# A change to a kernel

A Trainium2 kernel in raw Bass. Each change is traced through the code before it is run; then its result is given, and at the end why.

## The inputs

From the reference program:

~~~python
D_MODEL = 1024
BATCH = 1
SEQ = 1024
DEPTH = 1
SSM_WIDTH = 512
SSM_GROUP = 16
SSM_GROUPS = SSM_WIDTH // SSM_GROUP
SSM_STATE = 64
STEP_MIN = 0.001
STEP_MAX = 0.1
RET_HEADS = 4
RET_DK = 128
RET_DV = 256
RET_QK_WIDTH = RET_HEADS * RET_DK
RET_V_WIDTH = RET_HEADS * RET_DV
RET_CHUNK = 128
ROPE_BASE = 10000.0
D_FF = 4 * D_MODEL
EPS = 1e-6
IN_WIDTH = SSM_WIDTH + 2 * RET_QK_WIDTH + 2 * RET_V_WIDTH + 2 * D_MODEL
IN_SPLITS = (
    SSM_WIDTH,
    SSM_WIDTH + RET_QK_WIDTH,
    SSM_WIDTH + 2 * RET_QK_WIDTH,
    SSM_WIDTH + 2 * RET_QK_WIDTH + RET_V_WIDTH,
    SSM_WIDTH + 2 * RET_QK_WIDTH + 2 * RET_V_WIDTH,
    SSM_WIDTH + 2 * RET_QK_WIDTH + 2 * RET_V_WIDTH + D_MODEL,
)
kernel_name = "hybrid_s5_retention_gated_trunk"
_drawn_inputs = setup_inputs
def setup_inputs(seed: int = 0) -> dict:
    key = jax.random.key(seed)
    ks = jax.random.split(key, 24)
    f32 = jnp.float32
    nrm = lambda k, shape, scale: jax.random.normal(k, shape, f32) * scale
    G, P, C = SSM_GROUPS, SSM_STATE, SSM_GROUP
    x = jax.random.normal(ks[0], (BATCH, SEQ, D_MODEL), f32)
    w_in = nrm(ks[1], (DEPTH, D_MODEL, IN_WIDTH), D_MODEL ** -0.5)
    lam_re = -0.5 + nrm(ks[2], (DEPTH, G, P), 0.01)
    lam_im = math.pi * jnp.broadcast_to(jnp.arange(P, dtype=f32), (DEPTH, G, P)) + nrm(ks[3], (DEPTH, G, P), 0.01)
    b_re = nrm(ks[4], (DEPTH, G, P, C), (2.0 * C) ** -0.5)
    b_im = nrm(ks[5], (DEPTH, G, P, C), (2.0 * C) ** -0.5)
    c_re = nrm(ks[6], (DEPTH, G, C, P), (2.0 * P) ** -0.5)
    c_im = nrm(ks[7], (DEPTH, G, C, P), (2.0 * P) ** -0.5)
    d_skip = nrm(ks[8], (DEPTH, SSM_WIDTH), 1.0)
    log_step = jax.random.uniform(ks[9], (DEPTH, G), f32, math.log(STEP_MIN), math.log(STEP_MAX))
    w_glu = nrm(ks[10], (DEPTH, SSM_WIDTH, SSM_WIDTH), SSM_WIDTH ** -0.5)
    b_glu = nrm(ks[11], (DEPTH, SSM_WIDTH), 0.01)
    w_proj_ssm = nrm(ks[12], (DEPTH, SSM_WIDTH, D_MODEL), SSM_WIDTH ** -0.5)
    w_proj_ret = nrm(ks[13], (DEPTH, RET_V_WIDTH, D_MODEL), RET_V_WIDTH ** -0.5)
    w_out = nrm(ks[14], (DEPTH, D_MODEL, D_MODEL), D_MODEL ** -0.5)
    norm_mix = 1.0 + nrm(ks[15], (DEPTH, D_MODEL), 0.02)
    norm_mlp = 1.0 + nrm(ks[16], (DEPTH, D_MODEL), 0.02)
    w_up = nrm(ks[17], (DEPTH, D_MODEL, D_FF), D_MODEL ** -0.5)
    w_down = nrm(ks[18], (DEPTH, D_FF, D_MODEL), D_FF ** -0.5)
    norm_final = 1.0 + nrm(ks[19], (D_MODEL,), 0.02)
    return {"x": x, "w_in": w_in, "lam_re": lam_re, "lam_im": lam_im,
            "b_re": b_re, "b_im": b_im, "c_re": c_re, "c_im": c_im,
            "d_skip": d_skip, "log_step": log_step, "w_glu": w_glu, "b_glu": b_glu,
            "w_proj_ssm": w_proj_ssm, "w_proj_ret": w_proj_ret, "w_out": w_out,
            "norm_mix": norm_mix, "norm_mlp": norm_mlp, "w_up": w_up, "w_down": w_down,
            "norm_final": norm_final}
def setup_inputs(seed=0):
    import zlib
    import numpy as np
    out = dict(_drawn_inputs(seed))
    spreads = {}
    factors = {'lam_re': 64.0,
     'lam_im': 37.744,
     'b_re': 52.496,
     'b_im': 53.168,
     'c_re': 53.048,
     'c_im': 53.04,
     'log_step': 38.336,
     'b_glu': 45.957,
     'norm_mix': 3.938,
     'norm_mlp': 3.286,
     'norm_final': 8.182}
    for name, (base, spread) in spreads.items():
        noise = np.random.default_rng([zlib.crc32(name.encode()), seed]).standard_normal(out[name].shape)
        drawn = base * np.exp(spread * noise) if base else spread * noise
        out[name] = __import__('jax').numpy.asarray(drawn.astype(out[name].dtype))
    for name, factor in factors.items():
        out[name] = (out[name] * factor).astype(out[name].dtype)
    return out
~~~

## The kernel

This version passes the check below. Parts that the changes do not touch are left out, as marked.

~~~python
from contextlib import ExitStack
import concourse.bass as bass
from concourse import mybir
F32 = mybir.dt.float32
F32R = mybir.dt.float32r
BF16 = mybir.dt.bfloat16
I32 = mybir.dt.int32
ALU = mybir.AluOpType
ACT = mybir.ActivationFunctionType
P = 128
SEQ = 1024
D = 1024
KT = D // P
NCH = SEQ // P
HALF = 512
FF = 4096
FB = 512
N_FB = FF // FB
SSM = 512
GROUPS, STATE, CH = 32, 64, 16
T = P // CH
NT = SEQ // T
MT = SSM // P
PAIRS = GROUPS // 2
QP = PAIRS // MT
GB = 2 * QP
HEADS, DK, DV = 4, 128, 256
EPS = 1e-6
GA = MT + 2
COL_Q = SSM
COL_K = COL_Q + HEADS * DK
COL_V = COL_K + HEADS * DK
COL_G = COL_V + HEADS * DV
COL_GATE = COL_G + HEADS * DV
LD_U, LD_GATE, LD_GLU, LD_PA, LD_RET, LD_PB, LD_OUT, LD_MLP = 0, 4, 20, 22, 26, 50, 58, 66
GR_U, GR_GATE, GR_GLU, GR_PA, GR_RET, GR_PB, GR_OUT, GR_MLP = 0, 1, 5, 6, 8, 16, 18, 20
OUT_U, OUT_GATE, OUT_GLU, OUT_PA, OUT_RET, OUT_PB, OUT_OUT, OUT_MLP = 0, 8, 40, 48, 64, 128, 144, 160
SP_Z, SP_Y, SP_YA, SP_YB, SP_M, SP_Z2, SP_HID = 0, 16, 20, 28, 36, 52, 68
STEPS_FIRST, STEPS_MID, STEPS_LAST = (2, 3, 7), (1, 2, 5), (0, 1, 4)
LN2 = (0.693359375, -2.12194440e-4)
MAGIC = 12582912.0
# ... lines 42 to 53 left out
PER_BATCH = 13
PER_HEAD = 10 * NCH
class Chain:
    def __init__(self, eng, sem):
        self.eng, self.sem, self.n, self.off, self.mark = eng, sem, 0, 0, 0
    def link(self, ins):
        self.n += 1
        ins.then_inc(self.sem, 1)
        self.eng.wait_ge(self.sem, self.off + self.n)
    def enter(self, i, per):
        self.off, self.mark, self.per = i * per, self.n, per
    def leave(self, trips):
        assert self.n - self.mark == self.per, (self.n - self.mark, self.per)
        self.n += (trips - 1) * self.per
        self.off = 0
def build(nc, t):
    with ExitStack() as ctx:
        def sb(name, shape, dt=F32, where=ctx):
            return where.enter_context(nc.sbuf_tensor(name, shape, dt))
        def sem(name):
            return ctx.enter_context(nc.semaphore(name))
# ... lines 75 to 77 left out
        stage = sb("stage", [P, 2, 2 * HALF])
        w_hi = sb("w_hi", [P, 2, KT, HALF], F32R)
        w_lo = sb("w_lo", [P, 2, KT, HALF], F32R)
# ... lines 81 to 83 left out
        with ExitStack() as r:
            h_res = sb("h_res", [P, NCH, D], F32, r)
            hid_hi = sb("hid_hi", [P, FB // P, SEQ], F32R, r)
            with ExitStack() as q:
                hid_lo = sb("hid_lo", [P, FB // P, SEQ], F32R, q)
# ... lines 89 to 91 left out
        ctx.enter_context(nc.sbuf_tensor("region1", [P, 2 * KT * SEQ], F32))
# ... lines 93 to 167 left out
        with ExitStack() as r:
            m_hi = sb("m_hi", [P, KT, SEQ], F32R, r)
            m_lo = sb("m_lo", [P, KT, SEQ], F32R, r)
            ss2 = sb("ss2", [P, NCH], F32, r)
            rs2 = sb("rs2", [P, NCH], F32, r)
# ... lines 173 to 175 left out
            with ExitStack() as q:
                h_junk = sb("h_junk", [P, D], BF16, q)
                relu = sb("relu", [P, 2, HALF], F32, q)
        acc = ctx.enter_context(nc.psum_tensor("acc", [P, 4, HALF], F32))
        aux = ctx.enter_context(nc.psum_tensor("aux", [P, 4, HALF], F32))
        u_dram = nc.dram_tensor("u_dram", (MT, P, T, NT), F32, kind="Internal").ap()
        y_dram = nc.dram_tensor("y_dram", (MT, P, T, NT), F32, kind="Internal").ap()
        gate_dram = nc.dram_tensor("gate_dram", (2 * KT, P, SEQ), F32, kind="Internal").ap()
        ma_dram = nc.dram_tensor("ma_dram", (KT, P, SEQ), F32, kind="Internal").ap()
# ... lines 185 to 192 left out
        raw = [sem(f"raw{i}") for i in range(2)]
        raw_qkv = [sem(f"raw_qkv{i}") for i in range(2)]
        hi_pool = sem("hi_pool")
        w_ready = sem("w_ready")
        out_ready = sem("out_ready")
        out_free = sem("out_free")
        hi_done = sem("hi_done")
        hi_part = sem("hi_part")
        lo_done = sem("lo_done")
        chain_v = sem("chain_v")
        tick_pool = sem("tick_pool")
# ... lines 204 to 249 left out
        z2_turned = sem("z2_turned")
        squared = sem("squared")
        nf_in = sem("nf_in")
        f_ss = sem("f_ss")
        f_done = sem("f_done")
        f_rstd = sem("f_rstd")
        f_scaled = sem("f_scaled")
        f_done_pool = sem("f_done_pool")
        stored = sem("stored")
        nf = stage[:, 0, :]
        block = ctx.enter_context(nc.Block())
        @block.sync
        def _(sp):
            def load(n, src, k=2, waits=None):
                s = n % 2 if waits is None else waits[1]
                if waits is not None:
                    sp.wait_ge(w_ready, waits[0])
                elif n >= 2:
                    sp.wait_ge(w_ready, n - 1)
                sp.dma_start(stage[:, s, :].rearrange("p (k c) -> p k c", k=k), src).then_inc(raw[s], 16)
# ... lines 270 to 331 left out
            with sp.Fori(0, N_FB) as f:
                for i in range(4):
                    n = LD_MLP + i
                    load(n, w_up[:, 2 * i:2 * i + 2, bass.ds(f * FB, FB)], waits=(f * 8 + (n - 1), n % 2))
                for i in range(4):
                    n = LD_MLP + 4 + i
                    load(n, w_dn[:, bass.ds(f * (FB // P) + i, 1), :], k=1, waits=(f * 8 + (n - 1), n % 2))
            sp.wait_ge(w_ready, LD_MLP + 8 * N_FB)
            nfin = t["norm_final"]
            sp.dma_start(nf, bass.AP(tensor=nfin.tensor, offset=0, ap=[[0, P], [1, D]])).then_inc(nf_in, 16)
            for c in range(NCH):
                if c % 2 == 0 or c == NCH - 1:
                    sp.wait_ge(f_done, (c + 1) // 2 + 1)
                else:
                    sp.wait_ge(f_done_pool, c // 2 + 1)
                sp.dma_start(out_rows[:, c, :], h_res[:, c, :]).then_inc(stored, 16)
            sp.wait_ge(stored, 16 * NCH)
        @block.gpsimd
        def _(pool):
            def split(ready, count, s, slot, u0, n_done, freed=None, quiet=None):
                if freed is not None:
                    pool.wait_ge(out_ready, freed)
                pool.wait_ge(ready, count)
                if not isinstance(n_done, int):
                    pool.sem_inc(tick_pool, 1)
# ... lines 357 to 371 left out
            def regular(n, gr, i, seen, freed, quiet=None):
                split(raw[n % 2], 16 * (seen + 1), n % 2, gr % 2, 2 * i, n + 1, freed=freed if i == 0 else None,
                      quiet=quiet)
# ... lines 375 to 398 left out
            for i in range(4):
                n = LD_PB + i
                cast(raw[n % 2], 16 * (g_slot + i // 2 + 1), n % 2, GR_PB % 2, 2 * i, freed=OUT_PB - 8 if i == 0 else None)
            pool.wait_ge(lo_done, SP_YB + KT)
            for base, gr in ((LD_PB, GR_PB), (LD_OUT, GR_OUT)):
                for j in range(1 if base == LD_PB else 0, 2):
# ... lines 405 to 407 left out
            with pool.Fori(0, N_FB) as f:
                for b in range(2):
                    for i in range(4):
                        n = LD_MLP + 4 * b + i
                        split(raw[n % 2], f * 64 + 16 * (g_slot + (n - LD_PB) // 2 + 1), n % 2, (GR_MLP + b) % 2,
                              2 * i, f * 8 + (n + 1), freed=f * 24 + (OUT_MLP - 8 + 8 * b) if i == 0 else None)
            pool.wait_ge(nf_in, 16)
            for p, c in enumerate((1, 3, 5)):
                pool.wait_ge(f_scaled, p + 1)
                nc.gpsimd.tensor_tensor(h_res[:, c, :], h_res[:, c, :], nf, ALU.mult).then_inc(f_done_pool, 1)
        @block.tensor
        def _(pe):
            def three(out, s_hi, s_lo, m_hi_, m_lo_, first, last):
                nc.tensor.matmul(out, s_hi, m_hi_, start=first, stop=False)
                nc.tensor.matmul(out, s_hi, m_lo_, start=False, stop=False)
                return nc.tensor.matmul(out, s_lo, m_hi_, start=False, stop=last)
            def wait_bank(n):
                pe.wait_ge(out_free, n - 3)
# ... lines 426 to 679 left out
            def turn_z2(c):
                pe.wait_ge(z2_scaled, c + 1)
                for b in range(2):
                    n = 2 * c + b
                    if n >= 4:
                        pe.wait_ge(lo_done, SP_Z2 + n - 3)
                    for q in range(4):
                        k = 4 * b + q
                        mm = nc.tensor.transpose(aux[:, n % 4, q * P:(q + 1) * P], zb[:, c % 2, k * P:(k + 1) * P],
                                                 ident[:])
                    mm.then_inc(z2_turned, 1)
            for j in range(2):
                for c in range(NCH):
# ... lines 693 to 695 left out
                    for k in range(KT):
                        if n == OUT_OUT:
                            pe.wait_ge(lo_done, SP_M + 2 * k + 2)
                        if c == 0 and k % 2 == 0:
                            pe.wait_ge(w_ready, LD_OUT + 4 * j + k // 2 + 1)
                        mm = three(acc[:, n % 4, :], m_hi[:, k, c * P:(c + 1) * P], m_lo[:, k, c * P:(c + 1) * P],
                                   w_hi[:, slot, k, :], w_lo[:, slot, k, :], k == 0, k == KT - 1)
                    mm.then_inc(out_ready, 1)
                    if j == 1 and c >= 2:
                        turn_z2(c - 2)
            def mlp_block(f, first):
                pe.wait_ge(lo_done, SP_Z2 + 8)
                for half in range(2):
                    for q in range(FB // P):
                        n = OUT_MLP + 4 * half + q
                        slot = GR_MLP % 2
                        if first and n in (OUT_MLP + 1, OUT_MLP + 2):
                            turn_z2(NCH - 3 + n - OUT_MLP)
                        if half == 1 and q == 0:
                            pe.wait_ge(lo_done, SP_Z2 + 16)
                        pe.wait_ge(out_free, f * 24 + (n - 3))
                        for k in range(KT):
                            if half == 0 and q == 0 and k % 2 == 0:
                                pe.wait_ge(w_ready, f * 8 + (LD_MLP + k // 2 + 1))
                            mm = three(acc[:, n % 4, :], w_hi[:, slot, k, q * P:(q + 1) * P],
                                       w_lo[:, slot, k, q * P:(q + 1) * P], m_hi[:, k, half * HALF:(half + 1) * HALF],
                                       m_lo[:, k, half * HALF:(half + 1) * HALF], k == 0, k == KT - 1)
                        mm.then_inc(out_ready, 1)
                for j in range(2):
                    for c in range(NCH):
                        n = OUT_MLP + 8 + 8 * j + c
                        slot = (GR_MLP + 1) % 2
                        pe.wait_ge(out_free, f * 24 + (n - 3))
                        if j == 0 and c % 4 == 0:
                            pe.wait_ge(lo_done, f * 8 + (SP_HID + c + 4))
                        for q in range(FB // P):
                            if j == 0 and c == 0:
                                pe.wait_ge(w_ready, f * 8 + (LD_MLP + 4 + q + 1))
                            mm = three(acc[:, n % 4, :], hid_hi[:, q, c * P:(c + 1) * P],
                                       hid_lo[:, q, c * P:(c + 1) * P], w_hi[:, slot, 2 * q + j, :],
                                       w_lo[:, slot, 2 * q + j, :], q == 0, q == FB // P - 1)
                        mm.then_inc(out_ready, 1)
            mlp_block(0, True)
            with pe.Fori(1, N_FB) as f:
                mlp_block(f, False)
        @block.scalar
        def _(act):
            def hi_split(dst, src):
                nc.scalar.activation(dst, src, ACT.Copy).then_inc(hi_done, 1)
            def square_x(c):
                act.wait_ge(x_ready[c], 16)
# ... lines 747 to 988 left out
            def hi_z2(c):
                for b in range(2):
                    n = 2 * c + b
                    act.wait_ge(z2_turned, n + 1)
                    hi_split(m_hi[:, 4 * b:4 * b + 4, c * P:(c + 1) * P],
                             aux[:, n % 4, :].rearrange("p (k s) -> p k s", k=4))
            for c in range(NCH):
                act.wait_ge(out_free, OUT_OUT + NCH + c + 1)
                if c >= 1:
                    act.wait_ge(h_ss, c)
                nc.scalar.activation(h_junk[:], h_res[:, c, :], ACT.Square, accum_out=ss2[:, c:c + 1]).then_inc(h_ss, 1)
                if c >= 2:
                    hi_z2(c - 2)
            hi_z2(NCH - 2)
            hi_z2(NCH - 1)
            def mlp_block(f):
                act.wait_ge(out_free, f * 24 + OUT_MLP)
                for n in range(8):
                    half, q = n // 4, n % 4
                    act.wait_ge(out_ready, f * 24 + (OUT_MLP + n + 1))
                    act.wait_ge(lo_done, f * 8 + (SP_HID + n - 1))
                    nc.scalar.activation(relu[:, n % 2, :], acc[:, n % 4, :], ACT.Relu).then_inc(out_free, 1)
                    if n >= 1:
                        hidden_hi(f, n - 1)
                hidden_hi(f, 7)
            def hidden_hi(f, n):
                half, q = n // 4, n % 4
                act.wait_ge(squared, f * 8 + (n + 1))
                act.wait_ge(out_ready, f * 24 + (OUT_MLP - 4 + 4 * half))
                hi_split(hid_hi[:, q, half * HALF:(half + 1) * HALF], relu[:, n % 2, :])
            with act.Fori(0, N_FB) as f:
                mlp_block(f)
            for c in range(NCH):
                act.wait_ge(out_free, OUT_MLP + 24 * (N_FB - 1) + 16 + c + 1)
                if c >= 1:
                    act.wait_ge(f_ss, c)
                nc.scalar.activation(h_junk[:], h_res[:, c, :], ACT.Square, accum_out=ss2[:, c:c + 1])\
                  .then_inc(f_ss, 1)
                for s, after in ((1, 4), (3, 5), (5, 7)):
                    if c == after:
                        act.wait_ge(f_rstd, 1 if s < 4 else 2)
                        nc.scalar.activation(h_res[:, s, :], h_res[:, s, :], ACT.Copy, scale=rs2[:, s:s + 1])\
                          .then_inc(f_scaled, 1)
        @block.vector
        def _(dve):
            ch = Chain(dve, chain_v)
            link = ch.link
            V = nc.vector
            def lo_split(dst, src, hi):
                V.tensor_tensor(dst, src, hi.bitcast(F32), ALU.subtract).then_inc(lo_done, 1)
            def weight_lo(n, slot, u0, done):
# ... lines 1040 to 1505 left out
            def lo_z2(c):
                for b in range(2):
                    n = 2 * c + b
                    dve.wait_ge(hi_done, SP_Z2 + n + 1)
                    lo_split(m_lo[:, 4 * b:4 * b + 4, c * P:(c + 1) * P],
                             aux[:, n % 4, :].rearrange("p (k s) -> p k s", k=4),
                             m_hi[:, 4 * b:4 * b + 4, c * P:(c + 1) * P])
# ... lines 1513 to 1521 left out
            def mlp_block(f, last):
                dve.wait_ge(out_free, f * 24 + OUT_MLP)
                for n in range(8):
                    half, q = n // 4, n % 4
                    hs = slice(half * HALF, (half + 1) * HALF)
                    dve.wait_ge(out_free, f * 24 + (OUT_MLP + n + 1))
                    V.tensor_tensor(relu[:, n % 2, :], relu[:, n % 2, :], relu[:, n % 2, :], ALU.mult)\
                     .then_inc(squared, 1)
                    dve.wait_ge(hi_done, f * 8 + (SP_HID + n + 1))
                    lo_split(hid_lo[:, q, hs], relu[:, n % 2, :], hid_hi[:, q, hs])
                for j in range(2):
                    for c in range(NCH):
                        n = OUT_MLP + 8 + 8 * j + c
                        dve.wait_ge(out_ready, f * 24 + (n + 1))
                        hs = slice(j * HALF, (j + 1) * HALF)
                        V.tensor_tensor(h_res[:, c, hs], h_res[:, c, hs], acc[:, n % 4, :], ALU.add)\
                         .then_inc(out_free, 1)
                        if last and j == 1 and c == 4:
                            last_rstd(0, 4)
                            dve.wait_ge(f_rstd, 1)
                            dve.wait_ge(nf_in, 16)
                            last_norm(0)
                            last_norm(2)
                        if last and j == 1 and c == 6:
                            last_rstd(4, 2)
                            dve.wait_ge(f_rstd, 2)
            def last_rstd(c, n):
                dve.wait_ge(f_ss, c + n)
                rstd(rs2[:, c:c + n], ss2[:, c:c + n], D, done=f_rstd)
            def last_norm(c):
                V.scalar_tensor_tensor(out=h_res[:, c, :], in0=h_res[:, c, :], scalar=rs2[:, c:c + 1], in1=nf,
                                       op0=ALU.mult, op1=ALU.mult).then_inc(f_done, 1)
            with dve.Fori(0, N_FB - 1) as f:
                mlp_block(f, False)
            mlp_block(N_FB - 1, True)
            last_norm(4)
            last_rstd(6, 2)
            dve.wait_ge(f_rstd, 3)
            last_norm(6)
            last_norm(7)
_INS = ["x", "w_in", "lam_re", "lam_im", "b_re", "b_im", "c_re", "c_im", "d_skip", "log_step", "w_glu", "b_glu",
# ... lines 1563 to 1575 left out
def kernel(**inputs):
# ... lines 1577 to 1582 left out
    t = {name: nc.dram_tensor("in_" + name, a.shape, mybir.dt.from_np(a.dtype), kind="ExternalInput").ap()
         for name, a in arrays.items()}
    t["out"] = nc.dram_tensor("out", (1, SEQ, D), F32, kind="ExternalOutput").ap()
# ... lines 1586 to 1588 left out
~~~

## The check

Each version is built for the chip and then run in the instruction-level simulator with its race detector on. The run must end, and the outputs must be finite and agree with the reference within bounds. A version can fail by a data race, a semaphore race, a deadlock, NaN or inf, wrong values, a read of memory that it has not written, or a refusal by the build. The simulator fills memory that was never written with NaN and refuses most reads of bytes that still belong to an earlier tile.

## Change 1, to the kernel above

~~~diff
--- before.py
+++ after.py
@@ -14,8 +14,12 @@
 NCH = SEQ // P
 HALF = 512
 FF = 4096
-FB = 512
+FB = 256
 N_FB = FF // FB
+N_PLAIN = 2
+N_WIN = N_FB - N_PLAIN
+FT = FB // P
+KH = KT // 2
 SSM = 512
 GROUPS, STATE, CH = 32, 64, 16
 T = P // CH
@@ -35,7 +39,10 @@
 LD_U, LD_GATE, LD_GLU, LD_PA, LD_RET, LD_PB, LD_OUT, LD_MLP = 0, 4, 20, 22, 26, 50, 58, 66
 GR_U, GR_GATE, GR_GLU, GR_PA, GR_RET, GR_PB, GR_OUT, GR_MLP = 0, 1, 5, 6, 8, 16, 18, 20
 OUT_U, OUT_GATE, OUT_GLU, OUT_PA, OUT_RET, OUT_PB, OUT_OUT, OUT_MLP = 0, 8, 40, 48, 64, 128, 144, 160
+PLAIN_OUT = 20
+OUT_WIN = OUT_MLP + PLAIN_OUT * N_PLAIN
 SP_Z, SP_Y, SP_YA, SP_YB, SP_M, SP_Z2, SP_HID = 0, 16, 20, 28, 36, 52, 68
+DOWN_ORDER = (4, 5, 6, 7, 0, 1, 2, 3)
 STEPS_FIRST, STEPS_MID, STEPS_LAST = (2, 3, 7), (1, 2, 5), (0, 1, 4)
 LN2 = (0.693359375, -2.12194440e-4)
 MAGIC = 12582912.0
@@ -53,6 +60,7 @@
     return out
 PER_BATCH = 13
 PER_HEAD = 10 * NCH
+PER_WIN = 13
 class Chain:
     def __init__(self, eng, sem):
         self.eng, self.sem, self.n, self.off, self.mark = eng, sem, 0, 0, 0
@@ -76,16 +84,43 @@
         rs_bits = sb("rs_bits", [P, 4], I32)
         rs_tmp = sb("rs_tmp", [P, 4, 4])
         stage = sb("stage", [P, 2, 2 * HALF])
-        w_hi = sb("w_hi", [P, 2, KT, HALF], F32R)
-        w_lo = sb("w_lo", [P, 2, KT, HALF], F32R)
+        with ExitStack() as r:
+            w_hi = sb("w_hi", [P, 2, KT, HALF], F32R, r)
+            w_lo = sb("w_lo", [P, 2, KT, HALF], F32R, r)
+        with ExitStack() as r:
+            with ExitStack() as q:
+                pw_hi = sb("pw_hi", [P, KT, FB], F32R, q)
+                pw_lo = sb("pw_lo", [P, KT, FB], F32R, q)
+            with ExitStack() as q:
+                t_hi = sb("t_hi", [P, 3, KH, P], F32R, q)
+                t_lo = sb("t_lo", [P, 3, KH, P], F32R, q)
+                t_sum = sb("t_sum", [P, KH, P], F32, q)
+                c_tmp = sb("c_tmp", [P, HALF], F32, q)
+            sb("t_zone", [P, 2 * KT * FB], F32, r)
+            with ExitStack() as q:
+                s3_hi = sb("s3_hi", [P, KH, HALF], F32R, q)
+                s3_lo = sb("s3_lo", [P, KH, HALF], F32R, q)
+                s2_hi = sb("s2_hi", [P, KH, HALF], F32R, q)
+                s2_lo = sb("s2_lo", [P, KH, HALF], F32R, q)
+                s4_hi = sb("s4_hi", [P, KH, HALF], F32R, q)
+                s4_lo = sb("s4_lo", [P, KH, HALF], F32R, q)
+            s_part = sb("s_part", [P, KH, HALF], F32, r)
+            s3_sum = sb("s3_sum", [P, KH, HALF], F32, r)
+            sb("s_gap", [P, KH, HALF], F32, r)
+            s2_sum = sb("s2_sum", [P, KH, HALF], F32, r)
+            s1_sum = sb("s1_sum", [P, KH, HALF], F32, r)
+            s4_sum = sb("s4_sum", [P, KH, HALF], F32, r)
+        ctx.enter_context(nc.sbuf_tensor("region0", [P, 4 * KT * HALF], F32))
         with ExitStack() as r:
             z_hi = sb("z_hi", [P, KT, SEQ], F32R, r)
             z_lo = sb("z_lo", [P, KT, SEQ], F32R, r)
         with ExitStack() as r:
             h_res = sb("h_res", [P, NCH, D], F32, r)
-            hid_hi = sb("hid_hi", [P, FB // P, SEQ], F32R, r)
+            hid_hi = sb("hid_hi", [P, FT, SEQ], F32R, r)
+            dw_hi = sb("dw_hi", [P, 2, FT, HALF], F32R, r)
             with ExitStack() as q:
-                hid_lo = sb("hid_lo", [P, FB // P, SEQ], F32R, q)
+                hid_lo = sb("hid_lo", [P, FT, SEQ], F32R, q)
+                dw_lo = sb("dw_lo", [P, 2, FT, HALF], F32R, q)
             nmlp = sb("nmlp", [P, D], F32, r)
             sb("hid_gap", [P, D], F32, r)
             zb = sb("zb", [P, 2, D], F32, r)
@@ -174,8 +209,11 @@
                 gb_t = sb("gb_t", [P, 2, HALF], F32, q)
                 ma_t = sb("ma_t", [P, HALF], F32, q)
             with ExitStack() as q:
+                tmp = sb("tmp", [P, 3, HALF], F32, q)
+                relu = tmp
+            with ExitStack() as q:
+                sb("tmp_first", [P, 2, HALF], F32, q)
                 h_junk = sb("h_junk", [P, D], BF16, q)
-                relu = sb("relu", [P, 2, HALF], F32, q)
         acc = ctx.enter_context(nc.psum_tensor("acc", [P, 4, HALF], F32))
         aux = ctx.enter_context(nc.psum_tensor("aux", [P, 4, HALF], F32))
         u_dram = nc.dram_tensor("u_dram", (MT, P, T, NT), F32, kind="Internal").ap()
@@ -249,6 +287,15 @@
         z2_scaled = sem("z2_scaled")
         z2_turned = sem("z2_turned")
         squared = sem("squared")
+        s_raw = sem("s_raw")
+        s_cast = sem("s_cast")
+        s_done = sem("s_done")
+        pool_step = sem("pool_step")
+        t_ready = sem("t_ready")
+        dn_ready = sem("dn_ready")
+        prod = sem("prod")
+        taken = sem("taken")
+        p1_in = sem("p1_in")
         nf_in = sem("nf_in")
         f_ss = sem("f_ss")
         f_done = sem("f_done")
@@ -329,21 +376,35 @@
                         load(base + 4 * j + i, w[:, 2 * i:2 * i + 2, j * HALF:(j + 1) * HALF])
             w_up = t["w_up"][0].rearrange("(k p) c -> p k c", p=P)
             w_dn = t["w_down"][0].rearrange("(k p) c -> p k c", p=P)
-            with sp.Fori(0, N_FB) as f:
-                for i in range(4):
-                    n = LD_MLP + i
-                    load(n, w_up[:, 2 * i:2 * i + 2, bass.ds(f * FB, FB)], waits=(f * 8 + (n - 1), n % 2))
-                for i in range(4):
-                    n = LD_MLP + 4 + i
-                    load(n, w_dn[:, bass.ds(f * (FB // P) + i, 1), :], k=1, waits=(f * 8 + (n - 1), n % 2))
-            sp.wait_ge(w_ready, LD_MLP + 8 * N_FB)
+            for f in range(N_PLAIN):
+                for i in range(2):
+                    load(LD_MLP + 4 * f + i, w_up[:, KH * i:KH * i + KH, f * FB:(f + 1) * FB], k=KH)
+                for j in range(2):
+                    load(LD_MLP + 4 * f + 2 + j, w_dn[:, FT * f:FT * f + FT, j * HALF:(j + 1) * HALF])
+            def load_block(g, first):
+                for i in range(2):
+                    if first:
+                        sp.wait_ge(w_ready, LD_MLP + 4 * N_PLAIN - 1 + i)
+                    else:
+                        sp.wait_ge(dn_ready, g * 2 + (i - 1))
+                    sp.dma_start(stage[:, i, :].rearrange("p (k c) -> p k c", k=KH),
+                                 w_up[:, KH * i:KH * i + KH, bass.ds(g * FB + N_PLAIN * FB, FB)]).then_inc(raw[i], 16)
+                for j in range(2):
+                    sp.wait_ge(t_ready, g * 7 + (4 if j == 0 else 7))
+                    sp.dma_start(stage[:, j, :].rearrange("p (k c) -> p k c", k=FT),
+                                 w_dn[:, bass.ds(g * FT + N_PLAIN * FT, FT), j * HALF:(j + 1) * HALF])\
+                      .then_inc(raw[j], 16)
+            load_block(0, True)
+            with sp.Fori(1, N_WIN) as g:
+                load_block(g, False)
+            sp.wait_ge(dn_ready, 2 * N_WIN)
             nfin = t["norm_final"]
             sp.dma_start(nf, bass.AP(tensor=nfin.tensor, offset=0, ap=[[0, P], [1, D]])).then_inc(nf_in, 16)
-            for c in range(NCH):
-                if c % 2 == 0 or c == NCH - 1:
-                    sp.wait_ge(f_done, (c + 1) // 2 + 1)
+            for p, c in enumerate(DOWN_ORDER):
+                if p % 2 == 0 or p == NCH - 1:
+                    sp.wait_ge(f_done, (p + 1) // 2 + 1)
                 else:
-                    sp.wait_ge(f_done_pool, c // 2 + 1)
+                    sp.wait_ge(f_done_pool, p // 2 + 1)
                 sp.dma_start(out_rows[:, c, :], h_res[:, c, :]).then_inc(stored, 16)
             sp.wait_ge(stored, 16 * NCH)
         @block.gpsimd
@@ -405,14 +466,79 @@
                     for i in range(4):
                         n = base + 4 * j + i
                         regular(n, gr + j, i, g_slot + (n - LD_PB) // 2, OUT_PB + 8 * (gr + j - GR_PB) - 8)
-            with pool.Fori(0, N_FB) as f:
-                for b in range(2):
-                    for i in range(4):
-                        n = LD_MLP + 4 * b + i
-                        split(raw[n % 2], f * 64 + 16 * (g_slot + (n - LD_PB) // 2 + 1), n % 2, (GR_MLP + b) % 2,
-                              2 * i, f * 8 + (n + 1), freed=f * 24 + (OUT_MLP - 8 + 8 * b) if i == 0 else None)
+            def plain_split(n, dst_hi, dst_lo, done):
+                s = n % 2
+                pool.wait_ge(raw[s], 16 * (g_slot + (n - LD_PB) // 2 + 1))
+                nc.gpsimd.tensor_copy(dst_hi, stage[:, s, :]).then_inc(hi_pool, 1)
+                pool.wait_ge(hi_pool, done)
+                nc.gpsimd.tensor_tensor(dst_lo, stage[:, s, :], dst_hi.bitcast(F32), ALU.subtract)\
+                  .then_inc(w_ready, 1)
+            def flat(w):
+                return w.rearrange("p k c -> p (k c)")
+            for f in range(N_PLAIN):
+                pool.wait_ge(out_ready, OUT_MLP - 8 if f == 0 else OUT_MLP + 4)
+                for i in range(2):
+                    n = LD_MLP + 4 * f + i
+                    plain_split(n, flat(pw_hi[:, KH * i:KH * i + KH, :]), flat(pw_lo[:, KH * i:KH * i + KH, :]), n + 1)
+                if f == 0:
+                    pool.wait_ge(z2_turned, 2 * NCH)
+                for j in range(2):
+                    n = LD_MLP + 4 * f + 2 + j
+                    if f > 0:
+                        pool.wait_ge(out_ready, OUT_MLP + PLAIN_OUT * (f - 1) + 4 + 8 * (j + 1))
+                    plain_split(n, flat(dw_hi[:, j, :, :]), flat(dw_lo[:, j, :, :]), n + 1)
+            pc = Chain(pool, pool_step)
+            def win_block(g, first):
+                up = [stage[:, i, :].rearrange("p (k c) -> p k c", k=KH) for i in range(2)]
+                b11, b12 = up[0][:, :, 0:P], up[0][:, :, P:2 * P]
+                b21, b22 = up[1][:, :, 0:P], up[1][:, :, P:2 * P]
+                seen = g_slot + (LD_MLP - LD_PB) // 2 + 2 * N_PLAIN
+                def piece(i, src):
+                    slot = i % 3
+                    pool.sem_inc(tick_pool, 1)
+                    pc.link(nc.gpsimd.tensor_copy(t_hi[:, slot, :, :], src))
+                    nc.gpsimd.tensor_tensor(t_lo[:, slot, :, :], src, t_hi[:, slot, :, :].bitcast(F32), ALU.subtract)\
+                      .then_inc(t_ready, 1)
+                pool.wait_ge(raw[0], g * 32 + 16 * (seen + 1))
+                pc.link(nc.gpsimd.tensor_tensor(b12, b12, b11, ALU.subtract))
+                pool.wait_ge(raw[1], g * 32 + 16 * (seen + 1))
+                if first:
+                    pool.wait_ge(out_ready, OUT_MLP + PLAIN_OUT * (N_PLAIN - 1) + 4)
+                pc.link(nc.gpsimd.tensor_tensor(t_sum[:], b22, b12, ALU.subtract))
+                if not first:
+                    pool.wait_ge(prod, g * 7)
+                piece(0, b11)
+                piece(1, t_sum[:])
+                pool.wait_ge(t_ready, g * 7 + 1)
+                pc.link(nc.gpsimd.tensor_tensor(b11, t_sum[:], b11, ALU.subtract))
+                piece(2, b11)
+                pool.wait_ge(t_ready, g * 7 + 2)
+                pc.link(nc.gpsimd.tensor_tensor(t_sum[:], b21, t_sum[:], ALU.subtract))
+                pool.wait_ge(prod, g * 7 + 1)
+                piece(3, b12)
+                pool.wait_ge(prod, g * 7 + 2)
+                piece(4, t_sum[:])
+                pool.wait_ge(prod, g * 7 + 3)
+                piece(5, b22)
+                pool.wait_ge(prod, g * 7 + 4)
+                piece(6, b21)
+                for j in range(2):
+                    pool.wait_ge(raw[j], g * 32 + 16 * (seen + 2))
+                    if first:
+                        pool.wait_ge(out_ready, OUT_MLP + PLAIN_OUT * (N_PLAIN - 1) + 4 + 8 * (j + 1))
+                    else:
+                        pool.wait_ge(out_ready, g * 16 + (OUT_WIN - 16 + 8 * (j + 1)))
+                    hi, lo = flat(dw_hi[:, j, :, :]), flat(dw_lo[:, j, :, :])
+                    pool.sem_inc(tick_pool, 1)
+                    pc.link(nc.gpsimd.tensor_copy(hi, stage[:, j, :]))
+                    nc.gpsimd.tensor_tensor(lo, stage[:, j, :], hi.bitcast(F32), ALU.subtract).then_inc(dn_ready, 1)
+            win_block(0, True)
+            with pool.Fori(1, N_WIN) as g:
+                pc.enter(g, PER_WIN)
+                win_block(g, False)
+                pc.leave(N_WIN - 1)
             pool.wait_ge(nf_in, 16)
-            for p, c in enumerate((1, 3, 5)):
+            for p, c in enumerate((DOWN_ORDER[1], DOWN_ORDER[3], DOWN_ORDER[5])):
                 pool.wait_ge(f_scaled, p + 1)
                 nc.gpsimd.tensor_tensor(h_res[:, c, :], h_res[:, c, :], nf, ALU.mult).then_inc(f_done_pool, 1)
         @block.tensor
@@ -703,41 +829,67 @@
                     mm.then_inc(out_ready, 1)
                     if j == 1 and c >= 2:
                         turn_z2(c - 2)
-            def mlp_block(f, first):
-                pe.wait_ge(lo_done, SP_Z2 + 8)
+            def down(n0, h0, waits, order):
+                for j in range(2):
+                    for p, c in enumerate(order):
+                        n = n0 + 8 * j + p
+                        pe.wait_ge(out_free, n - 3)
+                        if j == 0 and p % 4 == 0:
+                            pe.wait_ge(lo_done, h0 + 2 + p // 2)
+                        if p == 0:
+                            pe.wait_ge(*waits[j])
+                        for q in range(FT):
+                            mm = three(acc[:, p % 4, :], hid_hi[:, q, c * P:(c + 1) * P],
+                                       hid_lo[:, q, c * P:(c + 1) * P], dw_hi[:, j, q, :], dw_lo[:, j, q, :],
+                                       q == 0, q == FT - 1)
+                        mm.then_inc(out_ready, 1)
+            def plain_block(f):
+                n0 = OUT_MLP + PLAIN_OUT * f
+                if f == 0:
+                    pe.wait_ge(lo_done, SP_Z2 + 8)
                 for half in range(2):
-                    for q in range(FB // P):
-                        n = OUT_MLP + 4 * half + q
-                        slot = GR_MLP % 2
-                        if first and n in (OUT_MLP + 1, OUT_MLP + 2):
+                    for q in range(FT):
+                        n = n0 + FT * half + q
+                        if f == 0 and n in (OUT_MLP + 1, OUT_MLP + 2):
                             turn_z2(NCH - 3 + n - OUT_MLP)
-                        if half == 1 and q == 0:
+                        if f == 0 and half == 1 and q == 0:
                             pe.wait_ge(lo_done, SP_Z2 + 16)
-                        pe.wait_ge(out_free, f * 24 + (n - 3))
+                        pe.wait_ge(out_free, n - 3)
                         for k in range(KT):
-                            if half == 0 and q == 0 and k % 2 == 0:
-                                pe.wait_ge(w_ready, f * 8 + (LD_MLP + k // 2 + 1))
-                            mm = three(acc[:, n % 4, :], w_hi[:, slot, k, q * P:(q + 1) * P],
-                                       w_lo[:, slot, k, q * P:(q + 1) * P], m_hi[:, k, half * HALF:(half + 1) * HALF],
+                            if half == 0 and q == 0 and k % KH == 0:
+                                pe.wait_ge(w_ready, LD_MLP + 4 * f + k // KH + 1)
+                            mm = three(acc[:, n % 4, :], pw_hi[:, k, q * P:(q + 1) * P],
+                                       pw_lo[:, k, q * P:(q + 1) * P], m_hi[:, k, half * HALF:(half + 1) * HALF],
                                        m_lo[:, k, half * HALF:(half + 1) * HALF], k == 0, k == KT - 1)
                         mm.then_inc(out_ready, 1)
-                for j in range(2):
-                    for c in range(NCH):
-                        n = OUT_MLP + 8 + 8 * j + c
-                        slot = (GR_MLP + 1) % 2
-                        pe.wait_ge(out_free, f * 24 + (n - 3))
-                        if j == 0 and c % 4 == 0:
-                            pe.wait_ge(lo_done, f * 8 + (SP_HID + c + 4))
-                        for q in range(FB // P):
-                            if j == 0 and c == 0:
-                                pe.wait_ge(w_ready, f * 8 + (LD_MLP + 4 + q + 1))
-                            mm = three(acc[:, n % 4, :], hid_hi[:, q, c * P:(c + 1) * P],
-                                       hid_lo[:, q, c * P:(c + 1) * P], w_hi[:, slot, 2 * q + j, :],
-                                       w_lo[:, slot, 2 * q + j, :], q == 0, q == FB // P - 1)
-                        mm.then_inc(out_ready, 1)
-            mlp_block(0, True)
-            with pe.Fori(1, N_FB) as f:
-                mlp_block(f, False)
+                down(n0 + 4, SP_HID + 4 * f, [(w_ready, LD_MLP + 4 * f + 3 + j) for j in range(2)], range(NCH))
+            def win_block(g, first):
+                a = {"A11": (m_hi[:, 0:KH, 0:HALF], m_lo[:, 0:KH, 0:HALF]),
+                     "A12": (m_hi[:, KH:KT, 0:HALF], m_lo[:, KH:KT, 0:HALF]),
+                     "A22": (m_hi[:, KH:KT, HALF:SEQ], m_lo[:, KH:KT, HALF:SEQ]),
+                     "S1": (m_hi[:, 0:KH, HALF:SEQ], m_lo[:, 0:KH, HALF:SEQ]),
+                     "S2": (s2_hi, s2_lo), "S3": (s3_hi, s3_lo), "S4": (s4_hi, s4_lo)}
+                if first:
+                    pe.wait_ge(s_done, 8)
+                else:
+                    pe.wait_ge(taken, g * 7)
+                for i, name in enumerate(("A11", "S2", "S3", "S1", "A22", "S4", "A12")):
+                    pe.wait_ge(t_ready, g * 7 + (i + 1))
+                    if i == 4:
+                        pe.wait_ge(p1_in, g + 1)
+                    if i > 4:
+                        pe.wait_ge(taken, g * 7 + (i - 4))
+                    for k in range(KH):
+                        mm = three(aux[:, i % 4, :], t_hi[:, i % 3, k, :], t_lo[:, i % 3, k, :],
+                                   a[name][0][:, k, :], a[name][1][:, k, :], k == 0, k == KH - 1)
+                    mm.then_inc(prod, 1)
+                down(g * 16 + OUT_WIN, g * 4 + (SP_HID + 4 * N_PLAIN), [(dn_ready, g * 2 + (1 + j)) for j in range(2)],
+                     DOWN_ORDER)
+            for f in range(N_PLAIN):
+                plain_block(f)
+            win_block(0, True)
+            with pe.Fori(1, N_WIN) as g:
+                win_block(g, False)
         @block.scalar
         def _(act):
             def hi_split(dst, src):
@@ -1001,33 +1153,59 @@
                     hi_z2(c - 2)
             hi_z2(NCH - 2)
             hi_z2(NCH - 1)
-            def mlp_block(f):
-                act.wait_ge(out_free, f * 24 + OUT_MLP)
-                for n in range(8):
-                    half, q = n // 4, n % 4
-                    act.wait_ge(out_ready, f * 24 + (OUT_MLP + n + 1))
-                    act.wait_ge(lo_done, f * 8 + (SP_HID + n - 1))
+            def hidden_hi(n, src, q, half):
+                act.wait_ge(squared, n + 1)
+                hi_split(hid_hi[:, q, half * HALF:(half + 1) * HALF], src)
+            def s_hi(n, dst, src):
+                act.wait_ge(s_raw, n)
+                nc.scalar.activation(dst, src, ACT.Copy).then_inc(s_cast, 1)
+            def plain_block(f):
+                n0 = OUT_MLP + PLAIN_OUT * f
+                act.wait_ge(out_free, n0)
+                for n in range(4):
+                    act.wait_ge(out_ready, n0 + n + 1)
+                    act.wait_ge(lo_done, SP_HID + 4 * f + n - 1)
                     nc.scalar.activation(relu[:, n % 2, :], acc[:, n % 4, :], ACT.Relu).then_inc(out_free, 1)
                     if n >= 1:
-                        hidden_hi(f, n - 1)
-                hidden_hi(f, 7)
-            def hidden_hi(f, n):
-                half, q = n // 4, n % 4
-                act.wait_ge(squared, f * 8 + (n + 1))
-                act.wait_ge(out_ready, f * 24 + (OUT_MLP - 4 + 4 * half))
-                hi_split(hid_hi[:, q, half * HALF:(half + 1) * HALF], relu[:, n % 2, :])
-            with act.Fori(0, N_FB) as f:
-                mlp_block(f)
-            for c in range(NCH):
-                act.wait_ge(out_free, OUT_MLP + 24 * (N_FB - 1) + 16 + c + 1)
-                if c >= 1:
-                    act.wait_ge(f_ss, c)
-                nc.scalar.activation(h_junk[:], h_res[:, c, :], ACT.Square, accum_out=ss2[:, c:c + 1])\
+                        hidden_hi(4 * f + n - 1, relu[:, (n - 1) % 2, :], (n - 1) % FT, (n - 1) // FT)
+                hidden_hi(4 * f + 3, relu[:, 1, :], 1, 1)
+            plain_block(0)
+            for u in range(2):
+                s_hi(3 + u, s2_hi[:, 2 * u:2 * u + 2, :], s2_sum[:, 2 * u:2 * u + 2, :])
+            for u in range(2):
+                s_hi(5 + u, s3_hi[:, 2 * u:2 * u + 2, :], s3_sum[:, 2 * u:2 * u + 2, :])
+            plain_block(1)
+            act.wait_ge(s_raw, 8)
+            for u in range(2):
+                nc.scalar.activation(m_hi[:, 2 * u:2 * u + 2, HALF:SEQ], s1_sum[:, 2 * u:2 * u + 2, :], ACT.Copy)\
+                  .then_inc(s_cast, 1)
+            for u in range(2):
+                act.wait_ge(s_done, 5 + u)
+                nc.scalar.activation(s4_hi[:, 2 * u:2 * u + 2, :], s4_sum[:, 2 * u:2 * u + 2, :], ACT.Copy)\
+                  .then_inc(s_cast, 1)
+            def win_block(g, first):
+                h0 = g * 4 + 4 * N_PLAIN
+                act.wait_ge(prod, g * 7 + 1)
+                act.wait_ge(lo_done, h0 + SP_HID)
+                nc.scalar.activation(tmp[:, 0, :], aux[:, 0, :], ACT.Copy).then_inc(p1_in, 1)
+                act.wait_ge(out_ready, g * 16 + OUT_WIN)
+                for i, (src, q, half) in enumerate(((c_tmp[:], 1, 1), (tmp[:, 2, :], 0, 1), (tmp[:, 1, :], 1, 0),
+                                                    (tmp[:, 0, :], 0, 0))):
+                    hidden_hi(h0 + i, src, q, half)
+            win_block(0, True)
+            with act.Fori(1, N_WIN) as g:
+                win_block(g, False)
+            for p, c in enumerate(DOWN_ORDER):
+                act.wait_ge(out_free, OUT_WIN + 16 * (N_WIN - 1) + 8 + p + 1)
+                if p >= 1:
+                    act.wait_ge(f_ss, p)
+                nc.scalar.activation(h_junk[:], h_res[:, c, :], ACT.Square, accum_out=ss2[:, p:p + 1])\
                   .then_inc(f_ss, 1)
                 for s, after in ((1, 4), (3, 5), (5, 7)):
-                    if c == after:
+                    if p == after:
+                        r = DOWN_ORDER[s]
                         act.wait_ge(f_rstd, 1 if s < 4 else 2)
-                        nc.scalar.activation(h_res[:, s, :], h_res[:, s, :], ACT.Copy, scale=rs2[:, s:s + 1])\
+                        nc.scalar.activation(h_res[:, r, :], h_res[:, r, :], ACT.Copy, scale=rs2[:, s:s + 1])\
                           .then_inc(f_scaled, 1)
         @block.vector
         def _(dve):
@@ -1519,41 +1697,128 @@
                     lo_z2(c - 2)
             lo_z2(NCH - 2)
             lo_z2(NCH - 1)
-            def mlp_block(f, last):
-                dve.wait_ge(out_free, f * 24 + OUT_MLP)
-                for n in range(8):
-                    half, q = n // 4, n % 4
+            def raw_pair(x, u):
+                return x[:, 2 * u:2 * u + 2, :]
+            def z_pair(w, kh, half, u):
+                return w[:, KH * kh + 2 * u:KH * kh + 2 * u + 2, half * HALF:(half + 1) * HALF].bitcast(F32)
+            def form_s1(u):
+                link(V.tensor_tensor(raw_pair(s1_sum, u), z_pair(m_hi, 0, 1, u), z_pair(m_hi, 1, 1, u), ALU.add))
+                link(V.tensor_tensor(raw_pair(s_part, u), z_pair(m_lo, 0, 1, u), z_pair(m_lo, 1, 1, u), ALU.add))
+                V.tensor_tensor(raw_pair(s1_sum, u), raw_pair(s1_sum, u), raw_pair(s_part, u), ALU.add).then_inc(s_raw, 1)
+            def form_s2(u):
+                dve.wait_ge(s_raw, 1 + u)
+                link(V.tensor_tensor(raw_pair(s2_sum, u), raw_pair(s1_sum, u), z_pair(m_hi, 0, 0, u), ALU.subtract))
+                V.tensor_tensor(raw_pair(s2_sum, u), raw_pair(s2_sum, u), z_pair(m_lo, 0, 0, u), ALU.subtract)\
+                 .then_inc(s_raw, 1)
+            def form_s3(u):
+                link(V.tensor_tensor(raw_pair(s3_sum, u), z_pair(m_hi, 0, 0, u), z_pair(m_hi, 0, 1, u), ALU.subtract))
+                link(V.tensor_tensor(raw_pair(s_part, u), z_pair(m_lo, 0, 0, u), z_pair(m_lo, 0, 1, u), ALU.subtract))
+                V.tensor_tensor(raw_pair(s3_sum, u), raw_pair(s3_sum, u), raw_pair(s_part, u), ALU.add).then_inc(s_raw, 1)
+            def form_s4(u):
+                dve.wait_ge(s_raw, 3 + u)
+                link(V.tensor_tensor(raw_pair(s4_sum, u), z_pair(m_hi, 1, 0, u), z_pair(m_lo, 1, 0, u), ALU.add))
+                V.tensor_tensor(raw_pair(s4_sum, u), raw_pair(s4_sum, u), raw_pair(s2_sum, u), ALU.subtract)\
+                 .then_inc(s_raw, 1)
+            def s_lo(n, dst, src, hi):
+                dve.wait_ge(s_cast, n)
+                V.tensor_tensor(dst, src, hi.bitcast(F32), ALU.subtract).then_inc(s_done, 1)
+            def lo_s1(u):
+                s_lo(5 + u, m_lo[:, 2 * u:2 * u + 2, HALF:SEQ], raw_pair(s1_sum, u), m_hi[:, 2 * u:2 * u + 2, HALF:SEQ])
+            def lo_s(n, hi, lo, src, u):
+                s_lo(n, lo[:, 2 * u:2 * u + 2, :], raw_pair(src, u), hi[:, 2 * u:2 * u + 2, :])
+            def down(n0, order):
+                for j in range(2):
+                    for p, c in enumerate(order):
+                        n = n0 + 8 * j + p
+                        dve.wait_ge(out_ready, n + 1)
+                        hs = slice(j * HALF, (j + 1) * HALF)
+                        V.tensor_tensor(h_res[:, c, hs], h_res[:, c, hs], acc[:, p % 4, :], ALU.add)\
+                         .then_inc(out_free, 1)
+                        yield j, p
+            def plain_block(f):
+                n0 = OUT_MLP + PLAIN_OUT * f
+                dve.wait_ge(out_free, n0)
+                for n in range(4):
+                    q, half = n % FT, n // FT
                     hs = slice(half * HALF, (half + 1) * HALF)
-                    dve.wait_ge(out_free, f * 24 + (OUT_MLP + n + 1))
+                    dve.wait_ge(out_free, n0 + n + 1)
                     V.tensor_tensor(relu[:, n % 2, :], relu[:, n % 2, :], relu[:, n % 2, :], ALU.mult)\
                      .then_inc(squared, 1)
-                    dve.wait_ge(hi_done, f * 8 + (SP_HID + n + 1))
+                    dve.wait_ge(hi_done, SP_HID + 4 * f + n + 1)
                     lo_split(hid_lo[:, q, hs], relu[:, n % 2, :], hid_hi[:, q, hs])
-                for j in range(2):
-                    for c in range(NCH):
-                        n = OUT_MLP + 8 + 8 * j + c
-                        dve.wait_ge(out_ready, f * 24 + (n + 1))
-                        hs = slice(j * HALF, (j + 1) * HALF)
-                        V.tensor_tensor(h_res[:, c, hs], h_res[:, c, hs], acc[:, n % 4, :], ALU.add)\
-                         .then_inc(out_free, 1)
-                        if last and j == 1 and c == 4:
-                            last_rstd(0, 4)
-                            dve.wait_ge(f_rstd, 1)
-                            dve.wait_ge(nf_in, 16)
-                            last_norm(0)
-                            last_norm(2)
-                        if last and j == 1 and c == 6:
-                            last_rstd(4, 2)
-                            dve.wait_ge(f_rstd, 2)
+                    if f == 0 and n < 2:
+                        form_s1(n)
+                    if f == 0 and n >= 2:
+                        form_s2(n - 2)
+                    if f == 1 and n < 2:
+                        for u in range(2):
+                            lo_s(2 * n + u + 1, (s2_hi, s3_hi)[n], (s2_lo, s3_lo)[n], (s2_sum, s3_sum)[n], u)
+                for j, p in down(n0 + 4, range(NCH)):
+                    if f == 0 and p % 4 == 3:
+                        (form_s3, form_s4)[j](p // 4)
+                    if f == 1 and j == 0 and p in (2, 5):
+                        lo_s1(p // 4)
+                    if f == 1 and j == 1 and p in (2, 5):
+                        lo_s(7 + p // 4, s4_hi, s4_lo, s4_sum, p // 4)
+            def win_block(g, last):
+                h0, n0 = g * 4 + 4 * N_PLAIN, g * 7
+                x, u, w, v = [tmp[:, i, :] for i in range(3)] + [c_tmp[:]]
+                def add(dst, src, bank):
+                    V.tensor_tensor(dst, src, aux[:, bank, :], ALU.add).then_inc(taken, 1)
+                def square(c, n):
+                    dve.wait_ge(taken, n0 + n)
+                    V.scalar_tensor_tensor(out=c, in0=c, scalar=0.0, in1=c, op0=ALU.max, op1=ALU.mult)\
+                     .then_inc(squared, 1)
+                def lo(i, src, q, half):
+                    hs = slice(half * HALF, (half + 1) * HALF)
+                    dve.wait_ge(hi_done, h0 + (SP_HID + i + 1))
+                    lo_split(hid_lo[:, q, hs], src, hid_hi[:, q, hs])
+                dve.wait_ge(p1_in, g + 1)
+                dve.wait_ge(prod, n0 + 2)
+                add(u, x, 1)
+                dve.wait_ge(prod, n0 + 3)
+                dve.wait_ge(taken, n0 + 1)
+                add(w, u, 2)
+                dve.wait_ge(prod, n0 + 4)
+                dve.wait_ge(taken, n0 + 2)
+                add(v, w, 3)
+                add(u, u, 3)
+                square(v, 3)
+                dve.wait_ge(prod, n0 + 5)
+                add(w, w, 0)
+                square(w, 5)
+                lo(0, v, 1, 1)
+                dve.wait_ge(prod, n0 + 6)
+                add(u, u, 1)
+                square(u, 6)
+                lo(1, w, 0, 1)
+                dve.wait_ge(prod, n0 + 7)
+                add(x, x, 2)
+                square(x, 7)
+                lo(2, u, 1, 0)
+                lo(3, x, 0, 0)
+                for j, p in down(g * 16 + OUT_WIN, DOWN_ORDER):
+                    if last and j == 1 and p == 4:
+                        last_rstd(0, 4)
+                        dve.wait_ge(f_rstd, 1)
+                        dve.wait_ge(nf_in, 16)
+                        last_norm(0)
+                        last_norm(2)
+                    if last and j == 1 and p == 6:
+                        last_rstd(4, 2)
+                        dve.wait_ge(f_rstd, 2)
             def last_rstd(c, n):
                 dve.wait_ge(f_ss, c + n)
                 rstd(rs2[:, c:c + n], ss2[:, c:c + n], D, done=f_rstd)
-            def last_norm(c):
-                V.scalar_tensor_tensor(out=h_res[:, c, :], in0=h_res[:, c, :], scalar=rs2[:, c:c + 1], in1=nf,
+            def last_norm(p):
+                c = DOWN_ORDER[p]
+                V.scalar_tensor_tensor(out=h_res[:, c, :], in0=h_res[:, c, :], scalar=rs2[:, p:p + 1], in1=nf,
                                        op0=ALU.mult, op1=ALU.mult).then_inc(f_done, 1)
-            with dve.Fori(0, N_FB - 1) as f:
-                mlp_block(f, False)
-            mlp_block(N_FB - 1, True)
+            for f in range(N_PLAIN):
+                plain_block(f)
+            with dve.Fori(0, N_WIN - 1) as g:
+                win_block(g, False)
+            win_block(N_WIN - 1, True)
             last_norm(4)
             last_rstd(6, 2)
             dve.wait_ge(f_rstd, 3)
~~~

### Trace

1. Hunks in diff order.
- Constants: FB 256, N_FB 16, N_PLAIN 2, N_WIN 14, FT 2, KH 4, OUT_WIN 200, DOWN_ORDER, PER_WIN 13.
- SBUF: w_hi/w_lo become views over region0, beside pw_*, t_*, c_tmp, s*_*; dw_hi/dw_lo are carved from the hid areas; tmp has three slots, and relu is its alias.
- Semaphores: s_raw, s_cast, s_done, pool_step, t_ready, dn_ready, prod, taken, p1_in.
- SP: plain loads, then load_block(g) on stage and raw.
- Pool: plain_split, win_block, and a Chain over pool_step.
- PE: down, plain_block, win_block on aux.
- ACT: s_hi, plain and window blocks, final squares in DOWN_ORDER.
- DVE: form_s*, lo_s, window sums, down.

2. Space. w_hi and w_lo took 32 KiB each, 64 KiB in all. The new region0 is 4·8·512·4 = 64 KiB. The pw pair is 8+8 KiB. The t group is 6+6+2+2 = 16 KiB. Six s buffers of 8 KiB fill offsets 16 to 64 KiB. hid_hi 8 plus dw_hi 8 equals the old 16 KiB, and the lo side does likewise. tmp is 6 KiB against the old 2+4. Nothing grows.

3. Does pw land on live weights? It covers w_hi slot 0, used by GR_OUT = 18. Pool waits `out_ready` at 152, the end of the j = 0 output pass, whose last index is 151. The s buffers cover the other slots. DVE first writes s1_sum after out_free 161, which follows out_ready 161, so the output projection has ended.

4. Does dw_lo overwrite zb? dw_lo and zb both lie at 56 to 64 KiB of region1. `pool.wait_ge(z2_turned, 2 * NCH)` comes before the first dw write. Block 1 rewrites dw[j] after out_ready 160+4+8(j+1), the end of that pass in block 0. Closed.

5. form_s1(0) reads m_lo, which DVE itself wrote. Is that ordered? It follows `dve.wait_ge(hi_done, SP_HID + 0 + 1)`. That increment comes from hidden_hi(0), which ACT issues in trip n = 1 after waiting lo_done at 68, all sixteen z2 splits. The chain closes through ACT.

6. s aliases. s_part shares bytes with s3_hi. ACT writes pair u of s3_hi after s_raw 5+u, when form_s3(u) has ended. s2_lo sits exactly on s2_sum, and form_s4, the last other reader of s2_sum, belongs to block 0, while lo_s on s2 belongs to block 1. s4_hi covers s1_sum; ACT waits s_done 5+u, after lo_s1(u). S1 replaces m_hi in the second sequence half after ACT has seen out_ready 184, so block 1's up products have ended. All ordered.

7. Algebra. Pool forms T1 = B12−B11, T2 = B22−T1, T3 = T2−B11 and −T4 = B21−T2. The products in order are P1, P6, P7, P5, −P4, P3, P2. DVE builds u = P1+P6, w = u+P7, v = w+P5 (C22), u += P5, w −= P4 (C21), u += P3 (C12), x = P1+P2 (C11). ACT stores them at (q, half) = (1,1), (0,1), (1,0), (0,0), in agreement.

8. PSUM. The aux banks are 0,1,2,3,0,1,2. Trip i = 4 waits p1_in g+1; i = 5 waits taken g·7+1, the add from bank 1; i = 6 waits g·7+2, the add from bank 2. The next block waits taken g·7. acc: 164, 184 and 200 are multiples of 4, so `p % 4` agrees with n % 4, and out_free n−3 frees each bank.

9. Loads and stage. The first window loads wait w_ready 73 and 74, the ends of loads 72 (slot 0) and 73 (slot 1). Slot 0 is reloaded at t_ready g·7+4, after pieces 0, 2 and 3 have read b11 and b12; slot 1 at g·7+7. For g = 1 the up loads wait dn_ready 1 and 2. The raw count before the window is g_slot + 8 + 4 = g_slot+12 loads per slot, with two more per window: 32 in semaphore units. Consistent.

10. Pool's t slots. Piece 3 waits prod g·7+1, then 2, 3 and 4 for pieces 4, 5 and 6. b11 is rewritten after t_ready g·7+1 and t_sum after g·7+2. The Trainium skill warns that consecutive Pool instructions are no barrier between cores; here each core works on its own partitions, and the dependent operations carry waits anyway.

11. The chain on pool_step. Links per window block: b12 (1), t_sum (2), pieces 0 and 1 (3, 4), b11 (5), piece 2 (6), t_sum (7), pieces 3 to 6 (8 to 11), two down casts (12, 13). PER_WIN = 13 satisfies the assertion in leave.
win_block(0, True) runs outside the loop with off = 0. It waits 1 to 13 and leaves self.n = 13 and the semaphore at 13.

12. What do the waits become inside `with pool.Fori(1, N_WIN) as g`? `pc.enter(g, PER_WIN)` executes `self.off, self.mark, self.per = i * per, self.n, per`, so off = g·13 while self.n stays 13. The first link raises self.n to 14 and emits `wait_ge(self.sem, self.off + self.n)`, that is g·13+14. At g = 1 the target is 27. The semaphore stood at 13 and this instruction makes it 14. The block's own 13 increments could only reach 26, and those after the first are queued behind the wait.

13. Could g start at 0? The neighbouring offsets say no: `g * 32 + 16 * (seen + 1)` for raw and `prod, g * 7` need g = 1 on the second window, and the old PE loop `Fori(1, N_FB)` used f·24 in the same way. Could another engine add to pool_step? Its only use is `pc = Chain(pool, pool_step)`. The helper's arithmetic fits a loop from 0; starting at 1 counts the first block twice, once in n and once in off.

14. Consequence. Pool stops after the first b12 subtraction of window 1. t_ready stays at 7, so PE waits for 8, SP waits for t_ready 11, and ACT and DVE wait on prod. Nothing breaks the circle.

15. Remaining places. The DVE loop is Fori(0, 13) plus a last block with g = 13, with no Chain links inside the loop. The final rstd columns are indexed by p and match `ss2[:, p:p + 1]`. h_junk overlaps tmp[:, 2], but each final square follows its own chunk's last down add. The two plain blocks and window 0 show no earlier race.

16. Weighing. Steps 2 to 10 leave no earlier fault. Step 12 is certain on every schedule: a wait for 27 against a value of 14, with the only incrementing engine behind it. The forecast is a deadlock in window 1 on Pool.

Verdict before the run: it deadlocks (chance of passing: 3 in 100).

### Result

The version deadlocked.

~~~text
DeadlockException: Deadlock detected!
simulate(): machine quiescent with 29 timeline(s) still parked — deadlock:
  core 0 I-4990: parked on SemWait { wait: SyncWait { sync_type: semaphore, id: 197, ant_name: Some("t_ready"), wait_mode: sem_ge_reg, wait_value: None, wait_reg: Some("PE_tmp_4987") }, receive_overhead_ns: 29 }
  core 0 I-673: parked on SemWait { wait: SyncWait { sync_type: semaphore, id: 196, ant_name: Some("pool_step"), wait_mode: sem_ge_reg, wait_value: None, wait_reg: Some("Pool_tmp_670") }, receive_overhead_ns: 8 }
  core 0 I-9036: parked on SemWait { wait: SyncWait { sync_type: semaphore, id: 197, ant_name: Some("t_ready"), wait_mode: sem_ge_reg, wait_value: None, wait_reg: Some("SP_tmp_321") }, receive_overhead_ns: 0 }
  core 0 I-9100: parked on SemWait { wait: SyncWait { sync_type: semaphore, id: 199, ant_name: Some("prod"), wait_mode: sem_ge_reg, wait_value: None, wait_reg: Some("Activation_tmp_6434") }, receive_overhead_ns: 4 }
  core 0
~~~

## Trying a fix

Step 12 found it: `Pool_tmp_670` holds 27 for `pool_step`, which stands at 14; the parked `t_ready` and `prod` waits follow. `pc.enter(g, PER_WIN)` set it off. The repair drops window 0's 13 links from `pc.n` locally, leaving `Chain.enter` to its other users.

~~~diff
--- before.py
+++ after.py
@@ -534,8 +534,9 @@
                     nc.gpsimd.tensor_tensor(lo, stage[:, j, :], hi.bitcast(F32), ALU.subtract).then_inc(dn_ready, 1)
             win_block(0, True)
+            pc.n -= PER_WIN
             with pool.Fori(1, N_WIN) as g:
                 pc.enter(g, PER_WIN)
                 win_block(g, False)
-                pc.leave(N_WIN - 1)
+                pc.leave(N_WIN)
             pool.wait_ge(nf_in, 16)
             for p, c in enumerate((DOWN_ORDER[1], DOWN_ORDER[3], DOWN_ORDER[5])):
~~~

With `pc.n` at 0, window g waits for 13g+1 to 13g+13: 14 to 26 at g = 1, the values its own links reach. The assertion still sees 13, and `leave(N_WIN)` ends at 182, the true total. The other g offsets (7, 16, 4, 2, 32) agree with window 1. The remaining risk is a race or an accuracy loss that the deadlock hid; a pass is more likely. Chance of passing: 77 in 100.

The patched version passed the check.

The patch cures the fault on every window: targets become 13g+1 to 13g+13, and no order is added or overlap lost. The run, not repeated on a chip, does not test the final total 182, which no later link reads. "holds 27" and "stands at 14" are not printed; both numbers are the code's arithmetic. That `Chain.enter` has "other users" is a guess at left-out lines. No second printed place needs mending.

## Why change 1 failed

A wait must not ask for more than the increments that do not themselves depend on it can supply. Here only Pool adds to `pool_step`, so the count must be met by links that Pool has already issued. `Chain.enter` therefore needs a running count without the trips already held in `i * per`. Before the change Pool's MLP loop was `pool.Fori(0, N_FB)`, with no peeled trip and no `Chain` link printed in it. A chip would hang too (not run).

The trace in hindsight. The forecast was right, by the true cause: step 12, with the link count of step 11. One false detail, in step 14: "ACT and DVE wait on prod". In window 1 DVE meets `dve.wait_ge(p1_in, g + 1)` first and waits for `p1_in` to reach 2; of the two, only ACT waits on `prod`, for 8. The verdict is unaffected. The message confirms Pool, PE, SP and Activation as placed; its printed part does not reach DVE. The patched version, which mends only the link count, met no race and no value out of bounds in the simulator, as steps 2 to 10 expected.

To carry over. When a counting helper that adds `i * per` to a running count is used in a loop starting at 1 after a peeled first trip, compute the first wait inside the loop and compare it with the increments that do not stand behind it.
